# A change to a kernel

A Trainium2 kernel in raw Bass for eight cores. Each change is traced through the code before it is run; then its result is given, and at the end why.

## The inputs

From the reference program:

~~~python
D_MODEL = 1024
BATCH = 1
SEQ = 512
DEPTH = 1
N_META = 16
BLOCK_Q = 128
EPS = 1e-6
ROPE_THETA = 10000.0
ATT_HEADS = 8
Q_LORA = 256
KV_LORA = 128
QK_NOPE = 64
QK_ROPE = 32
V_HEAD = 64
D_ATT = ATT_HEADS * V_HEAD
D_CONV = D_MODEL - D_ATT
CONV_WIDTH = 3
D_MIX = D_ATT + D_CONV
IN_COLS = Q_LORA + KV_LORA + QK_ROPE + 3 * D_CONV
PEER_HEADS = 8
N_KEYS = 128
N_EXPERTS = N_KEYS * N_KEYS
D_KEY = 256
PEER_TOPK = 16
PEER_BLOCK = 64
kernel_name = 'hymba_mla_shortconv_peer_layer'
_drawn_inputs = setup_inputs
def setup_inputs(seed: int = 0) -> dict:
    key = jax.random.key(seed)
    ks = jax.random.split(key, 24)
    f32 = jnp.float32
    def nrm(k, shape, scale):
        return jax.random.normal(k, shape, f32) * scale
    def gain(k, shape):
        return 1.0 + 0.02 * jax.random.normal(k, shape, f32)
    return {
        'x': nrm(ks[0], (BATCH, SEQ, D_MODEL), 1.0),
        'meta_tokens': nrm(ks[1], (N_META, D_MODEL), 1.0),
        'norm1_g': gain(ks[2], (DEPTH, D_MODEL)),
        'w_in': nrm(ks[3], (DEPTH, D_MODEL, IN_COLS), D_MODEL ** -0.5),
        'q_norm_g': gain(ks[4], (DEPTH, Q_LORA)),
        'w_uq': nrm(ks[5], (DEPTH, Q_LORA, ATT_HEADS * (QK_NOPE + QK_ROPE)), Q_LORA ** -0.5),
        'kv_norm_g': gain(ks[6], (DEPTH, KV_LORA)),
        'w_ukv': nrm(ks[7], (DEPTH, KV_LORA, ATT_HEADS * (QK_NOPE + V_HEAD)), KV_LORA ** -0.5),
        'conv_w': nrm(ks[8], (DEPTH, CONV_WIDTH, D_CONV), CONV_WIDTH ** -0.5),
        'conv_b': nrm(ks[9], (DEPTH, D_CONV), 0.01),
        'attn_out_g': gain(ks[10], (DEPTH, D_ATT)),
        'conv_out_g': gain(ks[11], (DEPTH, D_CONV)),
        'w_out': nrm(ks[12], (DEPTH, D_MIX, D_MODEL), D_MIX ** -0.5),
        'norm2_g': gain(ks[13], (DEPTH, D_MODEL)),
        'peer_w_query': nrm(ks[14], (DEPTH, D_MODEL, PEER_HEADS * D_KEY), D_MODEL ** -0.5),
        'peer_keys1': nrm(ks[15], (DEPTH, N_KEYS, D_KEY // 2), (D_KEY // 2) ** -0.5),
        'peer_keys2': nrm(ks[16], (DEPTH, N_KEYS, D_KEY // 2), (D_KEY // 2) ** -0.5),
        'peer_u': nrm(ks[17], (DEPTH, N_EXPERTS, D_MODEL), D_MODEL ** -0.5),
        'peer_v': nrm(ks[18], (DEPTH, N_EXPERTS, D_MODEL), PEER_HEADS ** -0.5),
        'final_g': gain(ks[19], (D_MODEL,)),
    }
def setup_inputs(seed=0):
    import zlib
    import numpy as np
    out = dict(_drawn_inputs(seed))
    spreads = {}
    factors = {'q_norm_g': 3.458,
     'conv_b': 4.998,
     'attn_out_g': 9.913,
     'conv_out_g': 10.423,
     'norm2_g': 9.596,
     'final_g': 8.05}
    for name, (base, spread) in spreads.items():
        noise = np.random.default_rng([zlib.crc32(name.encode()), seed]).standard_normal(out[name].shape)
        drawn = base * np.exp(spread * noise) if base else spread * noise
        out[name] = __import__('jax').numpy.asarray(drawn.astype(out[name].dtype))
    for name, factor in factors.items():
        out[name] = (out[name] * factor).astype(out[name].dtype)
    return out
~~~

## The kernel

This version passes the check below. Parts that the changes do not touch are left out, as marked.

~~~python
from contextlib import ExitStack
import concourse.bass as bass
import numpy as np
from concourse import mybir
CORES = 8
D = 1024
T = 512
META = 16
L = T + META
TOK = T // CORES
HALO = 2
OWN = TOK + HALO
QUAD = 32
KD = D // 128
EPS = 1e-6
HEADS, NOPE, ROPE, VDIM = 8, 64, 32, 64
QL, KVL = 256, 128
DC = 512
CONV_W = 3
NK = 128
TOPK = 16
PAIRS = HEADS // 2
SCALE = float(NOPE + ROPE) ** -0.5
NEG = -3.0e38
MASKED = -1.0e30
KTILES = 5
MT = 64
XPAD = T + 64
HALF_D = D // 2
PART_D = HALF_D // 2
WARM_UP = 4
FIRST = QL + KVL + ROPE
CONV_PARTS = 4
WIDE = 4
NCAND = WIDE * TOPK + (TOPK - WIDE) * 4
VAR_X, VAR_OWN, VAR_HALO, VAR_C, VAR_Q = 0, KTILES, KTILES + 1, KTILES + 2, 2 * KTILES + 2
NVAR = VAR_Q + 1
PART = 8
PARTS = TOPK // PART
ROWS = PAIRS * TOPK
SLOTS = 14
TAIL = 4
WSLOTS = 6
V_G1, V_GQ, V_GKV, V_GA, V_GC, V_G2 = 0, 8, 10, 11, 15, 19
V_CW, V_CB, V_ID = 27, 39, 43
NGAINS = V_ID
V_PAIR, V_IOTA, V_ONE = V_ID + 128, V_ID + 256, V_ID + 384
NSMALL = V_ONE + 1
GROUPS = [(a, a + PART) for a in range(0, ROWS - PART, PART)]
GROUPS += [(ROWS - PART, ROWS - TAIL), (ROWS - TAIL, ROWS)]
def row_at(n):
    return n // TOPK, n % TOPK
def group_at(n):
    first, last = GROUPS[n]
    return first // TOPK, slice(first % TOPK, (last - 1) % TOPK + 1)
def landed(n):
    return 16 * (n // SLOTS + 1)
def build_program(nc):
    f32, f32r, u32 = mybir.dt.float32, mybir.dt.float32r, mybir.dt.uint32
    ALU, ACT, AX = mybir.AluOpType, mybir.ActivationFunctionType, mybir.AxisListType
    def dram(name, shape):
        return nc.dram_tensor(name, shape, f32, kind="ExternalInput").ap()
# ... lines 63 to 72 left out
    y_d = nc.dram_tensor("y", (128, HALF_D), f32, kind="ExternalOutput").ap()
    ctx = ExitStack()
    with ctx:
        def sb(stack, name, shape, dt=f32):
            return stack.enter_context(nc.sbuf_tensor(name, shape, dt))
        small = sb(ctx, "small_t", [128, NSMALL])
        limit = sb(ctx, "limit_t", [128, 2, KTILES])
        ident, pair_sum = small[:, V_ID:V_ID + 128], small[:, V_PAIR:V_PAIR + 128]
# ... lines 81 to 86 left out
        keys = sb(ctx, "keys_t", [128, 2, NK])
        h1 = sb(ctx, "h1", [128, HALF_D])
        hT = sb(ctx, "hT", [128, KD, TOK])
        junk = sb(ctx, "junk", [128, KTILES * 128])
        ss2 = sb(ctx, "ss2", [128, 3])
        table = sb(ctx, "table", [128, 1])
        q_sb = sb(ctx, "q_sb", [128, 2, 128])
        qT = sb(ctx, "qT", [128, 2, 128])
# ... lines 95 to 117 left out
        wq = [sb(ctx, "wq0", [128, KD, DC])]
# ... lines 119 to 169 left out
        Q = [ctx.enter_context(nc.psum_tensor(f"Q{i}", [128, 1024], f32)) for i in range(4)]
        def bank(i, half):
            return Q[i][:, 512 * half:512 * half + 512]
        def across(i):
            return Q[i][:, :].rearrange("p (h n) -> p h n", h=2)[:, :, 0:L // 2]
        meta = slice(MT, MT + META)
        def lat_bank(i):
            return bank(0, 1) if i % 2 else bank(3, 0)
        hT_bank, key_bank = (bank(3, 0), bank(0, 1)), (bank(3, 1), bank(1, 1))
        def halves(columns):
            return columns.rearrange("p (h n) -> p h n", h=2)
        def sem(name):
            return ctx.enter_context(nc.semaphore(name))
        gains_loaded, small_loaded, own_loaded, keys_gain_loaded = (
            sem("gains_loaded"), sem("small_loaded"), sem("own_loaded"), sem("keys_gain_loaded"))
# ... lines 185 to 213 left out
        h1_ready, h1_turned, hT_ready, ss2_ready, ss2_paired, root2_ready, inv2_ready = (
            sem("h1_ready"), sem("h1_turned"), sem("hT_ready"), sem("ss2_ready"), sem("ss2_paired"), sem("root2_ready"), sem("inv2_ready"))
        x2_done = sem("x2_done")
        query_done, query_ready, query_turned, queryT_ready, keys_scored, scores_read = (
            sem("query_done"), sem("query_ready"), sem("query_turned"), sem("queryT_ready"), sem("keys_scored"), sem("scores_read"))
# ... lines 219 to 227 left out
        def _(sp):
# ... lines 229 to 235 left out
            def load_conv(n, h):
                ks = slice(KD // CONV_PARTS * h, KD // CONV_PARTS * (h + 1))
                sp.dma_start(w_conv[n][:, ks, :], wconv_d[n][:, ks, :]).then_inc(wconv_loaded[n][h], 16)
            load_conv(0, 0)
            load_conv(1, 0)
# ... lines 241 to 255 left out
            sp.dma_start(own[:, :], own_d).then_inc(own_loaded, 16)
            sp.dma_start(keys[:, :, :], keys_d).then_inc(keys_gain_loaded, 16)
            sp.dma_start(gain_halves[:, :], gain_d).then_inc(keys_gain_loaded, 16)
            sp.dma_start(wq[0][:, :, :], wq_d[0]).then_inc(wq_loaded[0], 16)
            sp.wait_ge(gates_done, 2)
            for n in range(1, PAIRS):
                sp.dma_start(wq[n][:, :, :], wq_d[n]).then_inc(wq_loaded[n], 16)
            sp.wait_ge(y_ready, 2)
            sp.dma_start(y_d, y_sb[:, :]).then_inc(y_stored, 16)
            sp.wait_ge(y_stored, 16)
        @block.tensor
        def _(pe):
            def parts_of(ap):
                return ap.rearrange("p a b r -> p (a b r)").bitcast(f32)
            def mm(out, lhsT, rhs, start, stop):
                return nc.tensor.matmul(out, lhsT, rhs, start=start, stop=stop)
# ... lines 272 to 299 left out
            last.then_inc(stats_done, 1)
            def conv_cu(ks):
                for k in ks:
                    for n in range(2):
                        pe.wait_ge(wconv_loaded[n][k // (KD // CONV_PARTS)], 16)
                        last = mm(bank(3, 0)[TOK * n:TOK * (n + 1), :], x[:, k, HALO:OWN], w_conv[n][:, k, :], k == 0, k == KD - 1)
                if k == KD - 1:
                    last.then_inc(gates_done, 1)
            def conv_b(ks):
                for k in ks:
                    pe.wait_ge(wconv_loaded[2][k // (KD // CONV_PARTS)], 16)
                    for a in (0, QUAD):
                        mm(bank(3, 1)[a:a + QUAD, :], x[:, k, HALO + a:HALO + a + QUAD], w_conv[2][:, k, :], k == 0, k == KD - 1)
                    for n in range(2):
                        a = TOK + QUAD * n
                        last = mm(bank(3, 1)[a:a + QUAD, :], x[:, k, 0:QUAD], w_conv[n][:, k, :], k == 0, k == KD - 1)
                if k == KD - 1:
                    last.then_inc(gates_done, 1)
            def turn_gates(n):
                pe.wait_ge(gates_taken, n + 1)
                for j in range(4):
                    last = nc.tensor.transpose(bank(3, n)[:, 128 * j:128 * (j + 1)], gates[:, n, 128 * j:128 * (j + 1)], ident)
                last.then_inc(gates_turned, 1)
# ... lines 323 to 328 left out
            for t in range(4):
                last = nc.tensor.transpose(bank(1, 0)[:, 128 * t:128 * (t + 1)], c_nat[:, t, :], ident)
            last.then_inc(c_turned, 1)
            pe.wait_ge(wuq_loaded, 16)
# ... lines 333 to 339 left out
            for t in range(4):
                nc.tensor.transpose(bank(0, 0)[:, 128 * t:128 * (t + 1)], parts_of(k_parts[:, t]), ident)
            nc.tensor.transpose(bank(0, 1)[:, 0:META], c_nat[meta, 4, :], ident[meta, meta])
            nc.tensor.transpose(bank(0, 1)[:, META:2 * META], parts_of(k_parts[meta, 4]), ident[meta, meta]).then_inc(k_turned, 1)
            conv_cu(range(2, 3))
            pe.wait_ge(q_copied, 1)
            for j in range(4):
                last = nc.tensor.transpose(bank(3, 1)[:, TOK * j:TOK * (j + 1)], q_nope[:, 128 * j:128 * (j + 1)], ident[0:TOK, 0:TOK])
            last.then_inc(q_turned, 1)
            conv_cu(range(3, 4))
            pe.wait_ge(wuk_limit_loaded, 32)
            pe.wait_ge(q_nopeT_ready, 1)
            for i in range(PAIRS):
                last = mm(bank(2, 0)[:, 128 * i:128 * (i + 1)], w_uk[:, i, :], q_nopeT[:, i].rearrange("p a t -> p (a t)"), True, True)
            last.then_inc(q_lat_done, 1)
            conv_cu(range(4, 5))
            pe.wait_ge(q_rotated, 1)
            for h in range(HEADS):
                last = nc.tensor.transpose(bank(2, 1)[:, TOK * h:TOK * (h + 1)], parts_of(q_parts[TOK:, h]), ident[TOK:, TOK:])
            last.then_inc(qr_turned, 1)
            def scores(i):
# ... lines 361 to 363 left out
                if i >= 2:
                    pe.wait_ge(max_ready, i - 1)
                cols = slice(128 * i, 128 * (i + 1))
                parts = [slice(n * L // 2, (n + 1) * L // 2) for n in range(2)]
                for n in range(2):
                    mm(bank(i % 2, n)[:, 0:L // 2], q_lat[:, cols], cT[:, parts[n]], True, False)
                if i == 0:
                    pe.wait_ge(q_ropeT_ready, 1)
                for n in range(2):
                    last = mm(bank(i % 2, n)[:, 0:L // 2], q_ropeT[:, cols], k_ropeT[:, parts[n]], False, True)
                last.then_inc(scores_done, 1)
            def turn_probs(i):
                pe.wait_ge(probs_ready, i + 1)
                if i:
                    pe.wait_ge(pT_ready, i)
                else:
                    pe.wait_ge(q_lat_ready, 1)
                for t in range(4):
                    nc.tensor.transpose(bank(2, 0)[:, 128 * t:128 * (t + 1)], probs[:, i % 2, 128 * t:128 * (t + 1)], ident)
                mm(bank(2, 1)[meta, 0:128], probs[:, i % 2, T:L], ident, True, True).then_inc(turned, 1)
            scores(0)
            scores(1)
# ... lines 386 to 396 left out
            for i in range(PAIRS // 2):
                pe.wait_ge(pT_ready, 2 * i + 2)
                if i == 0:
                    pe.wait_ge(z_ready, 1)
                else:
                    pe.wait_ge(max_ready, 3)
                cols = slice(256 * i, 256 * (i + 1))
                for t in range(4):
                    mm(lat_bank(i)[:, 0:256], c_nat[:, t, :], pT[:, t, cols], t == 0, False)
                mm(lat_bank(i)[:, 0:256], c_nat[meta, 4, :], pT_meta[meta, cols], False, True).then_inc(lat_done, 1)
                if i == 0:
                    turn_gates(1)
            def mix_squares(n, to):
                pe.wait_ge(mix_squared, n + 1)
                for a in (0, TOK):
                    last = mm(to[a:a + TOK, 0:1], mixed_sum[:, n, :], ones, True, True)
                last.then_inc(mix_stat, 1)
            def out_conv(js):
                pe.wait_ge(wout_loaded[1], 16)
                pe.wait_ge(mix_ready, 1)
                for j in js:
                    for half in range(2):
                        last = mm(bank(1, 0)[64 * half:64 * half + 64, :], mixed_g[:, 0, j, :], w_out[1][:, j, HALF_D * half:HALF_D * (half + 1)],
                                  j == 0, j == 3)
                if j == 3:
                    last.then_inc(mix_done, 1)
            pe.wait_ge(max_ready, 4)
            out_conv(range(0, 2))
            pe.wait_ge(wuv_loaded, 16)
            pe.wait_ge(lat_ready, PAIRS // 2)
            for h in range(HEADS):
                a = 64 * (h % 2)
                last = mm(bank(0, 0)[a:a + 64, TOK * (h // 2):TOK * (h // 2 + 1)], w_uv[:, VDIM * h:VDIM * (h + 1)],
                          o_lat[:, TOK * h:TOK * (h + 1)], True, True)
            last.then_inc(att_done, 1)
            mix_squares(0, bank(1, 1))
            out_conv(range(2, 4))
            def out_attention(part, js):
                pe.wait_ge(wout_loaded[0], 16)
                pe.wait_ge(mix_ready, 2)
                for j in js:
                    for half in range(2):
                        at = HALF_D * half + PART_D * part
                        last = mm(bank(2, part)[64 * half:64 * half + 64, 0:PART_D], mixed_g[:, 1, j, :], w_out[0][:, j, at:at + PART_D], j == 0, j == 3)
                if j == 3:
                    last.then_inc(mix_done, 1)
            def turn_stream(part):
                pe.wait_ge(h1_ready, part + 1)
                for j in range(2):
                    at = PART_D * part + 128 * j
                    last = nc.tensor.transpose(hT_bank[part][:, 128 * j:128 * (j + 1)], h1[:, at:at + 128], ident)
                last.then_inc(h1_turned, 1)
            out_attention(0, range(0, 2))
            mix_squares(1, bank(3, 1))
            out_attention(0, range(2, 4))
            out_attention(1, range(0, 3))
            turn_stream(0)
            out_attention(1, range(3, 4))
            turned_ks = [a + 2 * part + j for part in range(2) for j in range(2) for a in (0, 4)]
            def query(p, side, ks):
                pe.wait_ge(wq_loaded[p], 16)
                if p:
                    pe.wait_ge(query_ready, 2 * (p - 1) + side + 1)
                for n in ks:
                    k = turned_ks[n]
                    if p == 0:
                        pe.wait_ge(hT_ready, n // 4 + 1)
                    for hh in range(2):
                        at = 256 * hh + 128 * side
                        last = mm(bank(2, side)[64 * hh:64 * hh + 64, 0:128], hT[:, k, :], wq[p][:, k, at:at + 128], n == 0, n == KD - 1)
                if n == KD - 1:
                    last.then_inc(query_done, 1)
            def turn_query(p, side):
                pe.wait_ge(query_ready, 2 * p + side + 1)
                if p == 1:
                    pe.wait_ge(final_ready, 1)
                nc.tensor.transpose(bank(3, 0)[:, 128 * side:128 * (side + 1)], q_sb[:, side, :], ident).then_inc(query_turned, 1)
            def score_keys(p, side):
                pe.wait_ge(queryT_ready, 2 * p + side + 1)
                if p:
                    pe.wait_ge(scores_read, p)
                mm(key_bank[side][:, 0:128], qT[:, side, :], keys[:, side, :], True, True).then_inc(keys_scored, 1)
            def search(p):
                query(p, 0, range(0, KD // 2))
                if p == 0:
                    turn_stream(1)
                    query(p, 1, range(0, KD // 4))
                    pe.wait_ge(ss2_ready, 1)
                    mm(bank(3, 1)[:, 0:1], pair_sum, ss2[:, 0:1], True, True).then_inc(ss2_paired, 1)
                query(p, 0, range(KD // 2, KD))
                query(p, 1, range(KD // 4 if p == 0 else 0, KD // 2))
                pe.wait_ge(keys_gain_loaded, 32)
                turn_query(p, 0)
                query(p, 1, range(KD // 2, 3 * KD // 4))
                score_keys(p, 0)
                query(p, 1, range(3 * KD // 4, KD))
                turn_query(p, 1)
                score_keys(p, 1)
            search(0)
            for k in range(KD):
                for a in (0, TOK):
                    last = mm(Q[0][a:a + TOK, 128 * k:128 * (k + 1)], hT[:, k, :], ident, True, True)
            last.then_inc(x2_done, 1)
            for half in range(2):
                a = 64 * half
                mm(bank(1, 0)[a:a + 64, :], ident[a:a + 64, a:a + 64], h1[a:a + 64, :], True, False)
            pe.wait_ge(keys_gain_loaded, 32)
            mm(bank(3, 0), gain_halves[:, HALF_D:], gain_halves[:, 0:HALF_D], True, True).then_inc(final_spread, 1)
            def keep_warm(cols):
                mm(bank(2, 1)[:, 0:cols], ident, final_gain[:, 0:cols], True, True)
            def add_rows(n):
                for i in range(*GROUPS[n]):
                    pe.wait_ge(diag_ready, i + 1)
                    if i < ROWS - TAIL:
                        pe.wait_ge(row_loaded[i % SLOTS], landed(i))
                    else:
                        pe.wait_ge(tail_loaded[i - ROWS + TAIL], 16)
                    for half in range(2):
                        a = 64 * half
                        at = D + HALF_D * half
                        last = mm(bank(1, 0)[a:a + 64, :], w_diag[:, i % WSLOTS, :], ring[:, i % SLOTS, at:at + HALF_D], False, i == ROWS - 1)
                    last.then_inc(v_added, 1)
            search(1)
            for n in range(len(GROUPS)):
                add_rows(n)
                if n < 2:
                    search(n + 2)
                if n == len(GROUPS) - 2:
                    for _ in range(2):
                        keep_warm(HALF_D)
            pe.wait_ge(out_squared, 1)
            mm(bank(2, 0)[:, 0:1], pair_sum, ss2[:, 1:2], True, True).then_inc(out_paired, 1)
        @block.scalar
        def _(sc):
            def act(to, src, f, **kw):
                return nc.scalar.activation(to, src, f, **kw)
            def bring_table(f):
                act(table[:, :], eps[:, :], f)
# ... lines 535 to 545 left out
            for t in range(KTILES - 1):
                at = (KVL + ROPE) * (t % 3)
                act(junk[:, 128 * t:128 * t + KVL], bank(0, t // 3)[:, at:at + KVL], ACT.Square, accum_out=sums[:, t:t + 1])
            act(junk[MT:, T:T + KVL], bank(2, 1)[MT:, 0:KVL], ACT.Square, accum_out=sums[MT:, KTILES - 1:KTILES]).then_inc(kv_squared, 1)
            sc.wait_ge(var_ready, 1)
            act(root[:, :], var[:, :], ACT.Sqrt).then_inc(root_ready, 1)
            sc.wait_ge(inv_ready, 1)
            act(cqn[:, :], bank(1, 0)[0:TOK, 0:QL], ACT.Copy, scale=inv[0:TOK, VAR_Q:VAR_Q + 1]).then_inc(cqn_ready, 1)
            bring_table(ACT.Exp)
            sc.wait_ge(gains_loaded, 16)
            sc.wait_ge(cq_turned, 1)
            for j in range(2):
                last = act(cqT[:, j, :], bank(3, 1)[:, TOK * j:TOK * (j + 1)], ACT.Copy, scale=small[:, V_GQ + j:V_GQ + j + 1])
            last.then_inc(cqT_ready, 1)
            sc.wait_ge(c_turned, 1)
            act(cT[:, 0:T], bank(1, 0), ACT.Copy).then_inc(cT_ready, 1)
            sc.wait_ge(q_done, 1)
            act(q_nope[:, :], bank(2, 0)[0:TOK, :], ACT.Copy).then_inc(q_copied, 1)
            sc.wait_ge(q_turned, 1)
            for a in range(2):
                rows = slice(NOPE * a, NOPE * (a + 1))
                last = act(q_nopeT[rows, :, a, :], bank(3, 1)[rows, 0:PAIRS * TOK].rearrange("p (i t) -> p i t", t=TOK), ACT.Copy)
            last.then_inc(q_nopeT_ready, 1)
            sc.wait_ge(q_rope_ready, 1)
            act(q_parts[TOK:, :, 0], q_rot[TOK:, 2].unsqueeze(2).broadcast_to([TOK, HEADS, 2, ROPE]), ACT.Copy).then_inc(q_high_ready, 1)
            def take_gates(n):
                sc.wait_ge(gates_done, n + 1)
                act(gates[:, n, :], bank(3, n), ACT.Copy, scale=inv[:, VAR_OWN + n:VAR_OWN + n + 1]).then_inc(gates_taken, 1)
            sc.wait_ge(q_lat_done, 1)
            act(q_lat[:, :], bank(2, 0), ACT.Copy, scale=small[:, V_GKV:V_GKV + 1]).then_inc(q_lat_ready, 1)
            def exponentiate(i):
                sc.wait_ge(max_ready, i + 1)
                if i >= 2:
                    sc.wait_ge(turned, i - 1)
                act(probs[:, i % 2], shifted[:, i % 2], ACT.Exp, bias=row_neg[:, i:i + 1], scale=SCALE,
                    accum_out=row_sum[:, i:i + 1]).then_inc(exp_ready, 1)
            def copy_turned(i):
                sc.wait_ge(turned, i + 1)
                act(pT[:, :, 128 * i:128 * (i + 1)], bank(2, 0).rearrange("p (j q) -> p j q", j=4), ACT.Copy)
                act(pT_meta[meta, 128 * i:128 * (i + 1)], bank(2, 1)[meta, 0:128], ACT.Copy).then_inc(pT_ready, 1)
            exponentiate(0)
            exponentiate(1)
            take_gates(0)
            copy_turned(0)
            exponentiate(2)
            copy_turned(1)
            exponentiate(3)
            bring_table(ACT.Sqrt)
            copy_turned(2)
            take_gates(1)
            copy_turned(3)
            for i in range(PAIRS // 2):
                sc.wait_ge(lat_done, i + 1)
                act(o_lat[:, 256 * i:256 * (i + 1)], lat_bank(i)[:, 0:256], ACT.Copy, scale=small[:, V_GKV:V_GKV + 1]).then_inc(lat_ready, 1)
            for n in range(2):
                if n:
                    sc.wait_ge(mix_ready, 2)
                    act(mixed_sq[:, 1], bank(0, 0)[:, 0:4 * TOK].rearrange("p (j t) -> p j t", j=4), ACT.Square).then_inc(att_squared, 1)
                sc.wait_ge(mix_var, n + 1)
                act(stat_m[:, n, 1:2], stat_m[:, n, 0:1], ACT.Sqrt).then_inc(mix_root, 1)
            sc.wait_ge(h1_ready, 2)
            act(junk[:, 0:HALF_D], h1[:, :], ACT.Square, accum_out=ss2[:, 0:1]).then_inc(ss2_ready, 1)
            sc.wait_ge(ss2_paired, 1)
            sc.wait_ge(constants_set, 1)
            act(ss2[:, 2:3], bank(3, 1)[:, 0:1], ACT.Sqrt, bias=eps[:, :], scale=1.0 / D).then_inc(root2_ready, 1)
            def take_query(p):
                for side in range(2):
                    n = 2 * p + side
                    sc.wait_ge(query_done, n + 1)
                    if n == 0:
                        sc.wait_ge(inv2_ready, 1)
                    if p:
                        sc.wait_ge(query_turned, n - 1)
                    act(q_sb[:, side, :], bank(2, side)[:, 0:128], ACT.Copy, scale=ss2[:, 2:3]).then_inc(query_ready, 1)
                    sc.wait_ge(query_turned, n + 1)
                    if p:
                        sc.wait_ge(keys_scored, n - 1)
                    act(qT[:, side, :], bank(3, 0)[:, 128 * side:128 * (side + 1)], ACT.Copy).then_inc(queryT_ready, 1)
            def gate_of(p):
                sc.wait_ge(chosen, PARTS * (p + 1))
                act(gate[:, p, :], best[:, p, :], ACT.Exp, bias=neg_best[:, p:p + 1], accum_out=gate_sum[:, p:p + 1]).then_inc(gate_exp, 1)
            def gelu_of(n):
                p, part = group_at(n)
                sc.wait_ge(part_dotted, n + 1)
                act(acts[:, p, part], dots[:, p, part], ACT.Gelu_apprx_tanh, scale=ss2[:, 2:3]).then_inc(gelu_ready, 1)
            def diag_of(n):
                sc.wait_ge(weight_ready, n + 1)
                for i in range(*GROUPS[n]):
                    p, j = row_at(i)
                    if i >= WSLOTS:
                        sc.wait_ge(v_added, i - WSLOTS + 1)
                    act(w_diag[:, i % WSLOTS, :], stacked_ident, ACT.Copy, scale=weight[:, p, j:j + 1]).then_inc(diag_ready, 1)
            take_query(0)
            sc.wait_ge(final_spread, 1)
            act(final_gain[:, :], bank(3, 0), ACT.Copy).then_inc(final_ready, 1)
            gate_of(0)
            take_query(1)
            for n in range(len(GROUPS)):
                gelu_of(n)
                diag_of(n)
                if n < 2:
                    take_query(n + 2)
                if n < 3:
                    gate_of(n + 1)
            bring_table(ACT.Sqrt)
            sc.wait_ge(v_added, ROWS)
            act(junk[:, 0:HALF_D], bank(1, 0), ACT.Square, accum_out=ss2[:, 1:2]).then_inc(out_squared, 1)
            sc.wait_ge(out_paired, 1)
            act(ss2[:, 0:1], bank(2, 0)[:, 0:1], ACT.Sqrt, bias=eps[:, :], scale=1.0 / D).then_inc(out_root, 1)
            sc.wait_ge(out_inv, 1)
            act(y_sb[:, PART_D:], y_gained[:, PART_D:], ACT.Copy, scale=ss2[:, 2:3]).then_inc(y_ready, 1)
        @block.gpsimd
        def _(pool):
            for n in range(ROWS - TAIL):
                p, j = row_at(n)
                if n == 0:
                    pool.wait_ge(top_chosen, 1)
                elif n == 1 or j % PART == 0:
                    pool.wait_ge(chosen, n // PART + 1)
                if n >= SLOTS:
                    pool.wait_ge(v_added, n - SLOTS + 1)
                nc.gpsimd.indirect_dma_start(ring[:, n % SLOTS, :], None, experts_d,
                                             bass.IndirectOffsetOnAxis(ap=expert[:, p, j:j + 1], axis=0)).then_inc(row_loaded[n % SLOTS], 16)
            halves_d = experts_d.rearrange("e (h d) -> (e h) d", h=2)
            pool.wait_ge(halves_ready, 1)
            for h in range(2):
                for i in range(TAIL):
                    n = ROWS - TAIL + i
                    if h == 0:
                        pool.wait_ge(v_added, n - SLOTS + 1)
                    nc.gpsimd.indirect_dma_start(ring[:, n % SLOTS, D * h:D * (h + 1)], None, halves_d,
                                                 bass.IndirectOffsetOnAxis(ap=half_row[:, h, i:i + 1], axis=0)).then_inc(
                                                     tail_loaded[i] if h else row_loaded[n % SLOTS], 16)
        @block.vector
        def _(dve):
            steps = [0]
            V = nc.vector
            def chain(ins):
                steps[0] += 1
                ins.then_inc(dve_step, 1)
                dve.wait_ge(dve_step, steps[0])
            def vec(at, j=0):
                return small[:, at + j:at + j + 1]
            V.memset(eps[:, :], EPS).then_inc(constants_set, 1)
            V.memset(junk[:, 0:512], 0.0).then_inc(constants_set, 1)
# ... lines 691 to 697 left out
            for k in range(KD):
                dve.wait_ge(sq_ready, k + 1)
                V.tensor_scalar(x[:, k, 0:L], x[:, k, 0:L], vec(V_G1, k), None, ALU.mult).then_inc(x_ready, 1)
                if k:
                    if k >= 2:
                        dve.wait_ge(sq_added, k - 1)
                    last = V.tensor_tensor(total[:, 0:L], sq[:, 0] if k == 1 else total[:, 0:L], sq[:, k % 2], ALU.add)
                    last.then_inc(sq_added if k < KD - 1 else total_ready, 1)
            dve.wait_ge(stats_done, 1)
            chain(V.tensor_scalar(var[:, 0:VAR_C], bank(1, 1)[:, 0:VAR_C], 1.0 / D, EPS, ALU.mult, ALU.add))
            chain(V.tensor_scalar(eps_var[:, :], var[:, 0:KTILES + 1], EPS, None, ALU.mult))
            dve.wait_ge(cq_squared, 1)
            dve.wait_ge(kv_squared, 1)
# ... lines 711 to 716 left out
            HR = ROPE // 2
            raw_keys = [(slice(0, 128), 0, 3, bank(0, 0)), (slice(0, 128), 3, 4, bank(0, 1)), (slice(MT, 128), 4, 5, bank(2, 1))]
            for p, a, b, src in raw_keys:
                src = src[p, 0:(KVL + ROPE) * (b - a)].rearrange("p (t f) -> p t f", f=KVL + ROPE)[:, :, 0:KVL]
# ... lines 721 to 740 left out
            def block_keys(tiles):
                for t in tiles:
                    n = 128 if t < KTILES - 1 else META
                    chain(V.tensor_scalar(mask[:, 128 * t:128 * t + n], iota[:, 0:n], limit[:, 0, t:t + 1], MASKED, ALU.is_gt, ALU.mult))
                    last = V.scalar_tensor_tensor(mask[:, 128 * t:128 * t + n], iota[:, 0:n], limit[:, 1, t:t + 1], mask[:, 128 * t:128 * t + n],
                                                  ALU.is_lt, ALU.mult)
                chain(last)
# ... lines 748 to 760 left out
            def maximum(i):
                dve.wait_ge(scores_done, i + 1)
                if i >= 2:
                    dve.wait_ge(exp_ready, i - 1)
                chain(V.tensor_tensor_reduce(out=halves(shifted[:, i % 2]), in0=across(i % 2), in1=halves(mask[:, :]), scale=1.0, scalar=NEG,
                                             op0=ALU.add, op1=ALU.max, accum_out=row_max[:, i:i + 1]))
                V.tensor_scalar(row_neg[:, i:i + 1], row_max[:, i:i + 1], -SCALE, None, ALU.mult).then_inc(max_ready, 1)
            def normalise(i):
                dve.wait_ge(exp_ready, i + 1)
                chain(V.reciprocal(row_inv[:, i:i + 1], row_sum[:, i:i + 1]))
                V.tensor_scalar(probs[:, i % 2], probs[:, i % 2], row_inv[:, i:i + 1], None, ALU.mult).then_inc(probs_ready, 1)
            maximum(0)
            maximum(1)
# ... lines 774 to 795 left out
            chain(V.tensor_tensor(zT[:, :, 0:HALO], z_c[:, :, 0:HALO], bcu[:, :, TOK + QUAD:TOK + QUAD + HALO], ALU.mult))
            def over_halo(at):
                return small[:, at:at + 4].unsqueeze(2).broadcast_to([128, 4, HALO])
            for n in range(CONV_W):
                last = V.tensor_tensor(first_taps[:, n], zT[:, :, n:n + HALO], over_halo(V_CW + 4 * n), ALU.mult)
# ... lines 801 to 805 left out
            def add_squares(n):
                V.tensor_reduce(mixed_sum[:, n, :], mixed_sq[:, n].rearrange("p j t -> p t j"), AX.X, ALU.add).then_inc(mix_squared, 1)
            def with_gain(n, src, gain):
                V.tensor_tensor(mixed_g[:, n], src, small[:, gain:gain + 4].unsqueeze(2).broadcast_to([128, 4, TOK]), ALU.mult).then_inc(mix_ready, 1)
# ... lines 810 to 813 left out
            def mix(n, stat_bank):
                dve.wait_ge(mix_stat, n + 1)
                V.tensor_scalar(stat_m[:, n, 0:1], stat_bank[:, 0:1], 1.0 / DC, EPS, ALU.mult, ALU.add).then_inc(mix_var, 1)
                dve.wait_ge(mix_root, n + 1)
                chain(V.reciprocal(stat_m[:, n, 2:3], stat_m[:, n, 1:2]))
# ... lines 819 to 827 left out
            for part in range(2):
                dve.wait_ge(mix_done, part + 2)
                at = slice(PART_D * part, PART_D * (part + 1))
                V.scalar_tensor_tensor(h1[:, at], bank(2, part)[:, 0:PART_D], stat_m[:, 1, 2:3], h1[:, at], ALU.mult, ALU.add).then_inc(h1_ready, 1)
                dve.wait_ge(h1_turned, part + 1)
                js = slice(2 * part, 2 * part + 2)
                hT_k = hT[:, :, :].rearrange("p (a j) t -> p j a t", a=2)[:, js]
                g2_k = small[:, V_G2:V_G2 + KD].rearrange("p (a j) -> p j a", a=2)[:, js].unsqueeze(3).broadcast_to([128, 2, 2, TOK])
                V.tensor_tensor(hT_k, hT_bank[part][:, 0:PART_D].rearrange("p (j a t) -> p j a t", j=2, a=2), g2_k, ALU.mult).then_inc(hT_ready, 1)
            dve.wait_ge(root2_ready, 1)
            steps[0] += 1
            V.reciprocal(ss2[:, 2:3], ss2[:, 2:3]).then_inc(inv2_ready, 1)
            steps[0] -= 1
            def next8(values, vals, idx):
                chain(V.max(vals, values))
                return V.max_index(idx, vals, values)
            def look_up(p, part, n, rank, known=0):
                ranks = iota[:, 0:n].unsqueeze(1).unsqueeze(1).broadcast_to([128, PART, 2, n])
                chain(V.tensor_tensor(hit[:, :, :, 0:n], rank.unsqueeze(3).broadcast_to([128, PART, 2, n]), ranks, ALU.is_equal))
                chain(V.tensor_tensor(hit[:, :, :, 0:n], hit[:, :, :, 0:n], topi_f[:, :, 0:n].unsqueeze(1).broadcast_to([128, PART, 2, n]), ALU.mult))
                with nc.allow_low_precision(reason="whole numbers below NK * NK, of which all but two terms are zero"):
                    V.tensor_reduce(expert[:, p, part.start + known:part.stop], hit[:, known:, :, 0:n], AX.XY, ALU.add).then_inc(chosen, 1)
            def pair_up(to, a, b):
                shape = [128, a.shape[1], b.shape[1]]
                return V.tensor_tensor(to, a.unsqueeze(2).broadcast_to(shape), b.unsqueeze(1).broadcast_to(shape), ALU.add)
            def choose(p):
                first, others = slice(0, PART), slice(PART, TOPK)
                for side in range(2):
                    dve.wait_ge(keys_scored, 2 * p + side + 1)
                    last = next8(key_bank[side][:, 0:128], topv[:, side, first], topi[:, side, first])
                pair_up(cand[:, 0:PART * PART].rearrange("p (a b) -> p a b", a=PART), topv[:, 0, first], topv[:, 1, first])
                V.tensor_scalar(topi_f[:, 0, first], topi[:, 0, first], float(NK), None, ALU.mult)
                chain(last)
                if p == 0:
                    with nc.allow_low_precision(reason="whole numbers below NK * NK"):
                        V.scalar_tensor_tensor(expert[:, p, 0:1], topi[:, 0, 0:1], float(NK), topi[:, 1, 0:1], ALU.mult, ALU.add).then_inc(top_chosen, 1)
                chain(V.tensor_copy(topi_f[:, 1, first], topi[:, 1, first]))
                chain(next8(cand[:, 0:PART * PART], best[:, p, first], flat[:, :]))
                V.tensor_scalar(digit[:, 0], flat[:, :], 3, None, ALU.logical_shift_right)
                chain(V.tensor_scalar(digit[:, 1], flat[:, :], 7, None, ALU.bitwise_and))
                look_up(p, first, PART, digit[:, 0:2].rearrange("p s k -> p k s"), 1 if p == 0 else 0)
                V.tensor_scalar(neg_best[:, p:p + 1], best[:, p, 0:1], -1.0, None, ALU.mult)
                for side in range(2):
                    last = V.match_replace(rest[:, side, :], topv[:, side, first], key_bank[side][:, 0:128], NEG)
                chain(last)
                dve.sem_inc(scores_read, 1)
                for side in range(2):
                    last = next8(rest[:, side, :], topv[:, side, others], topi[:, side, others])
                pair_up(cand[:, 0:WIDE * TOPK].rearrange("p (a b) -> p a b", a=WIDE), topv[:, 0, 0:WIDE], topv[:, 1])
                chain(last)
                V.tensor_scalar(topi_f[:, 0, others], topi[:, 0, others], float(NK), None, ALU.mult)
                V.tensor_copy(topi_f[:, 1, others], topi[:, 1, others])
                chain(pair_up(cand[:, WIDE * TOPK:].rearrange("p (a b) -> p a b", b=4), topv[:, 0, WIDE:], topv[:, 1, 0:4]))
                chain(V.match_replace(cand2[:, :], best[:, p, first], cand[:, :], NEG))
                chain(next8(cand2[:, :], best[:, p, others], flat[:, :]))
                V.tensor_scalar(digit[:, 0], flat[:, :], 2, None, ALU.logical_shift_right)
                V.tensor_scalar(digit[:, 1], flat[:, :], 4, None, ALU.logical_shift_right)
                V.tensor_scalar(digit[:, 2], flat[:, :], 12, None, ALU.bitwise_and)
                V.tensor_scalar(digit[:, 3], flat[:, :], 3, None, ALU.bitwise_and)
                chain(V.tensor_scalar(digit[:, 4], flat[:, :], TOPK * WIDE, None, ALU.bitwise_and))
                V.scalar_tensor_tensor(pos[:, :, 0], digit[:, 0], -12.0, digit[:, 1], ALU.add, ALU.max)
                chain(V.scalar_tensor_tensor(pos[:, :, 1], digit[:, 4], 0.0, digit[:, 2], ALU.is_equal, ALU.mult))
                chain(V.tensor_tensor(pos[:, :, 1], pos[:, :, 1], digit[:, 3], ALU.add))
                look_up(p, others, TOPK, pos[:, :, :])
            def invert_gate(p):
                dve.wait_ge(gate_exp, p + 1)
                chain(V.reciprocal(gate_inv[:, p:p + 1], gate_sum[:, p:p + 1]))
            def dot_rows(n):
                first, last = GROUPS[n]
                for i in range(first, last):
                    p, j = row_at(i)
                    dve.wait_ge(row_loaded[i % SLOTS], landed(i))
                    V.tensor_tensor_reduce(out=ring[:, i % SLOTS, 0:D], in0=ring[:, i % SLOTS, 0:D], in1=Q[0][:, :], scale=1.0, scalar=0.0,
                                           op0=ALU.mult, op1=ALU.add, accum_out=dots[:, p, j:j + 1]).then_inc(u_dotted, 1)
                dve.wait_ge(u_dotted, last)
                dve.sem_inc(part_dotted, 1)
            def weigh(n):
                p, part = group_at(n)
                dve.wait_ge(gelu_ready, n + 1)
                V.scalar_tensor_tensor(weight[:, p, part], acts[:, p, part], gate_inv[:, p:p + 1], gate[:, p, part],
                                       ALU.mult, ALU.mult).then_inc(weight_ready, 1)
            choose(0)
            dve.wait_ge(x2_done, 1)
            for n in range(len(GROUPS)):
                dot_rows(n)
                if n in (0, 2, 4, 6):
                    invert_gate(n // 2)
                weigh(n)
                if n < 3:
                    choose(n + 1)
                if n == 2:
                    dve.wait_ge(chosen, PARTS * PAIRS)
                    chain(V.tensor_scalar(half_row[:, 0, :], expert[:, PAIRS - 1, TOPK - TAIL:], 1, None, ALU.logical_shift_left))
                    V.tensor_scalar(half_row[:, 1, :], half_row[:, 0, :], 1, None, ALU.bitwise_or).then_inc(halves_ready, 1)
            dve.wait_ge(out_squared, 1)
            V.tensor_tensor(y_gained[:, :], bank(1, 0), final_gain[:, :], ALU.mult)
            dve.wait_ge(out_root, 1)
            V.reciprocal(ss2[:, 2:3], ss2[:, 0:1]).then_inc(out_inv, 1)
            dve.wait_ge(out_inv, 1)
            V.tensor_scalar(y_sb[:, 0:PART_D], y_gained[:, 0:PART_D], ss2[:, 2:3], None, ALU.mult).then_inc(y_ready, 1)
def _rope_table(position):
    inv = (1.0 / (np.float32(10000.0) ** (np.arange(0, ROPE, 2, dtype=np.float32) / np.float32(ROPE)))).astype(np.float32)
    angle = position.astype(np.float32)[..., None] * inv
    cos, sin = np.cos(angle), np.sin(angle)
    return np.stack([np.concatenate([cos, cos], -1), np.concatenate([-sin, sin], -1)], -2).astype(np.float32)
def _lay_out(x, meta_tokens, norm1_g, w_in, q_norm_g, w_uq, kv_norm_g, w_ukv, conv_w, conv_b, attn_out_g, conv_out_g,
             w_out, norm2_g, peer_w_query, peer_keys1, peer_keys2, peer_u, peer_v, final_g):
    c = np.ascontiguousarray
    def columns(g):
        return g.reshape(-1, 128).T
    def by_k(w):
        return c(w.reshape(-1, 128, w.shape[-1]).transpose(1, 0, 2))
    def split(rows):
        return c(rows.reshape(-1, 2, HALF_D).transpose(1, 0, 2).reshape(-1, HALF_D))
    wi = w_in[0]
    o3 = QL + KVL + ROPE
    bcu = [wi[:, o3 + n * DC:o3 + (n + 1) * DC] for n in range(3)]
    q = w_uq[0].reshape(QL, HEADS, NOPE + ROPE)
    kv = w_ukv[0].reshape(KVL, HEADS, NOPE + VDIM)
    p = np.arange(128)
    constants = [np.eye(128), (p[:, None] % TOK == p[None, :] % TOK), np.tile(p, (128, 1)), np.ones((128, 1))]
    small = np.concatenate([columns(norm1_g[0]), columns(q_norm_g[0]), columns(kv_norm_g[0]), columns(attn_out_g[0]), columns(conv_out_g[0]),
                            columns(norm2_g[0]), columns(conv_w[0].reshape(-1)), columns(conv_b[0])]
                           + [a.astype(np.float32) for a in constants], 1)
    seq = np.concatenate([meta_tokens, x[0]], 0)
    shared = {
        "small": c(small),
        "final_gain": c(np.concatenate([final_g.reshape(2, HALF_D), (p[None, :] // TOK == np.arange(2)[:, None]).astype(np.float32)], 1)),
        "w_first": by_k(wi[:, :o3]),
        "w_uq": by_k(np.concatenate([q[:, :, :NOPE].reshape(QL, -1), q[:, :, NOPE:].reshape(QL, -1)], 1)),
# ... lines 958 to 961 left out
        "w_query": np.stack([by_k(peer_w_query[0][:, DC * n:DC * (n + 1)]) for n in range(PAIRS)]),
        "keys": c(np.stack([peer_keys1[0].T, peer_keys2[0].T], 1)),
        "experts": c(np.concatenate([peer_u[0], peer_v[0]], 1)),
    }
    maps = []
    for core in range(CORES):
        at = META + TOK * core
        order = (at - HALO + np.arange(L)) % L
        key_pos = np.concatenate([order[:T], np.zeros(MT, int), order[T:], np.zeros(128 - MT - META, int)])
        places = np.stack([HALO + p % TOK, np.full(128, L - (at - HALO))], 1)
        maps.append(shared | {
            "x_cols": c(seq[order].T.reshape(KD, 128, L).transpose(1, 0, 2)),
            "own_split": split(seq[at:at + TOK]),
            "limit": (places[:, :, None] - 128 * np.arange(KTILES)).astype(np.float32),
            "rope_k": c(_rope_table(key_pos).reshape(KTILES, 128, 2, ROPE).transpose(1, 0, 2, 3)),
            "rope_q": _rope_table(at + np.arange(TOK)),
        })
    return maps
def kernel(**inputs):
    import concourse.bacc as bacc
    from concourse.bass_utils import run_bass_kernel_spmd
    maps = _lay_out(**{n: np.asarray(a) for n, a in inputs.items()})
    nc = bacc.Bacc("TRN2", target_bir_lowering=False, num_devices=1)
    build_program(nc)
    result = run_bass_kernel_spmd(nc, maps, core_ids=list(range(CORES)))
    y = np.stack([r["y"] for r in result.results])
    return np.ascontiguousarray(y.reshape(CORES, 2, TOK, HALF_D).transpose(0, 2, 1, 3).reshape(1, T, D))
~~~

## The check

Each version is built for the chip and then run in the instruction-level simulator with its race detector on. The run must end, and the outputs must be finite and agree with the reference within bounds. A version can fail by a data race, a semaphore race, a deadlock, NaN or inf, wrong values, a read of memory that it has not written, or a refusal by the build. The simulator fills memory that was never written with NaN and refuses most reads of bytes that still belong to an earlier tile. The race detector takes semaphore waits and drains, with what follows from them, as order. Queue order serves between TensorE's matmuls and transposes, except in the row-tile case below; on another engine it does not order a compute instruction's write after an earlier compute instruction's read, whatever the distance. It also counts as data races, when nothing orders them, two engines on one PSUM bank and 32-partition quadrant, reads included; two matmuls from different row tiles of one tiling mode into one bank and quadrant; and two Pool instructions in which different Q7 cores both read or both write the same 16 partitions, the cores being counted from each operand's start partition. A wait on an engine's compute instruction covers its earlier compute instructions. Most reads of SBUF or PSUM bytes last written under another tensor's name are refused, padding included.

## Change 1, to the kernel above

~~~diff
--- before.py
+++ after.py
@@ -453,45 +453,43 @@
             turn_stream(0)
             out_attention(1, range(3, 4))
             turned_ks = [a + 2 * part + j for part in range(2) for j in range(2) for a in (0, 4)]
-            def query(p, side, ks):
+            def query(p, ns):
                 pe.wait_ge(wq_loaded[p], 16)
                 if p:
-                    pe.wait_ge(query_ready, 2 * (p - 1) + side + 1)
-                for n in ks:
+                    pe.wait_ge(query_ready, 2 * p)
+                for n in ns:
                     k = turned_ks[n]
                     if p == 0:
                         pe.wait_ge(hT_ready, n // 4 + 1)
                     for hh in range(2):
-                        at = 256 * hh + 128 * side
-                        last = mm(bank(2, side)[64 * hh:64 * hh + 64, 0:128], hT[:, k, :], wq[p][:, k, at:at + 128], n == 0, n == KD - 1)
+                        last = mm(bank(2, 0)[64 * hh:64 * hh + 64, 0:256], hT[:, k, :], wq[p][:, k, 256 * hh:256 * (hh + 1)], n == 0, n == KD - 1)
                 if n == KD - 1:
                     last.then_inc(query_done, 1)
-            def turn_query(p, side):
-                pe.wait_ge(query_ready, 2 * p + side + 1)
+            def turn_query(p):
+                pe.wait_ge(query_ready, 2 * p + 2)
                 if p == 1:
                     pe.wait_ge(final_ready, 1)
-                nc.tensor.transpose(bank(3, 0)[:, 128 * side:128 * (side + 1)], q_sb[:, side, :], ident).then_inc(query_turned, 1)
-            def score_keys(p, side):
-                pe.wait_ge(queryT_ready, 2 * p + side + 1)
+                for side in range(2):
+                    last = nc.tensor.transpose(bank(3, 0)[:, 128 * side:128 * (side + 1)], q_sb[:, side, :], ident)
+                last.then_inc(query_turned, 1)
+            def score_keys(p):
+                pe.wait_ge(keys_gain_loaded, 32)
+                pe.wait_ge(queryT_ready, 2 * p + 2)
                 if p:
                     pe.wait_ge(scores_read, p)
-                mm(key_bank[side][:, 0:128], qT[:, side, :], keys[:, side, :], True, True).then_inc(keys_scored, 1)
+                for side in range(2):
+                    mm(key_bank[side][:, 0:128], qT[:, side, :], keys[:, side, :], True, True).then_inc(keys_scored, 1)
             def search(p):
-                query(p, 0, range(0, KD // 2))
+                query(p, range(0, KD // 4))
                 if p == 0:
                     turn_stream(1)
-                    query(p, 1, range(0, KD // 4))
+                query(p, range(KD // 4, KD // 2))
+                if p == 0:
                     pe.wait_ge(ss2_ready, 1)
                     mm(bank(3, 1)[:, 0:1], pair_sum, ss2[:, 0:1], True, True).then_inc(ss2_paired, 1)
-                query(p, 0, range(KD // 2, KD))
-                query(p, 1, range(KD // 4 if p == 0 else 0, KD // 2))
-                pe.wait_ge(keys_gain_loaded, 32)
-                turn_query(p, 0)
-                query(p, 1, range(KD // 2, 3 * KD // 4))
-                score_keys(p, 0)
-                query(p, 1, range(3 * KD // 4, KD))
-                turn_query(p, 1)
-                score_keys(p, 1)
+                query(p, range(KD // 2, KD))
+                turn_query(p)
+                score_keys(p)
             search(0)
             for k in range(KD):
                 for a in (0, TOK):
@@ -609,18 +607,19 @@
             sc.wait_ge(constants_set, 1)
             act(ss2[:, 2:3], bank(3, 1)[:, 0:1], ACT.Sqrt, bias=eps[:, :], scale=1.0 / D).then_inc(root2_ready, 1)
             def take_query(p):
-                for side in range(2):
-                    n = 2 * p + side
-                    sc.wait_ge(query_done, n + 1)
-                    if n == 0:
-                        sc.wait_ge(inv2_ready, 1)
-                    if p:
-                        sc.wait_ge(query_turned, n - 1)
-                    act(q_sb[:, side, :], bank(2, side)[:, 0:128], ACT.Copy, scale=ss2[:, 2:3]).then_inc(query_ready, 1)
-                    sc.wait_ge(query_turned, n + 1)
-                    if p:
-                        sc.wait_ge(keys_scored, n - 1)
-                    act(qT[:, side, :], bank(3, 0)[:, 128 * side:128 * (side + 1)], ACT.Copy).then_inc(queryT_ready, 1)
+                sides = slice(0, 1) if p == 0 else slice(0, 2)
+                columns = slice(0, 128 * sides.stop)
+                sc.wait_ge(query_done, p + 1)
+                if p == 0:
+                    sc.wait_ge(inv2_ready, 1)
+                else:
+                    sc.wait_ge(query_turned, p)
+                act(q_sb[:, sides, :], bank(2, 0)[:, columns].rearrange("p (s n) -> p s n", n=128), ACT.Copy,
+                    scale=ss2[:, 2:3]).then_inc(query_ready, sides.stop)
+                sc.wait_ge(query_turned, p + 1)
+                if p:
+                    sc.wait_ge(keys_scored, 2 * p)
+                act(qT[:, sides, :], bank(3, 0)[:, columns].rearrange("p (s n) -> p s n", n=128), ACT.Copy).then_inc(queryT_ready, sides.stop)
             def gate_of(p):
                 sc.wait_ge(chosen, PARTS * (p + 1))
                 act(gate[:, p, :], best[:, p, :], ACT.Exp, bias=neg_best[:, p:p + 1], accum_out=gate_sum[:, p:p + 1]).then_inc(gate_exp, 1)
@@ -906,6 +905,11 @@
                 dve.wait_ge(gelu_ready, n + 1)
                 V.scalar_tensor_tensor(weight[:, p, part], acts[:, p, part], gate_inv[:, p:p + 1], gate[:, p, part],
                                        ALU.mult, ALU.mult).then_inc(weight_ready, 1)
+            dve.wait_ge(query_done, 1)
+            dve.wait_ge(inv2_ready, 1)
+            V.tensor_scalar(q_sb[:, 1, :], bank(2, 0)[:, 128:256], ss2[:, 2:3], None, ALU.mult).then_inc(query_ready, 1)
+            dve.wait_ge(query_turned, 1)
+            V.tensor_copy(qT[:, 1, :], bank(3, 0)[:, 128:256]).then_inc(queryT_ready, 1)
             choose(0)
             dve.wait_ge(x2_done, 1)
             for n in range(len(GROUPS)):
~~~

### Trace

1. Hunks in order.
 - PE `query(p, ns)`: one 256-column group per pair in `bank(2, 0)`, replacing one 128-column group per side in `bank(2, 0)` and `bank(2, 1)`; `query_done` now counts once per pair, and the wait is `query_ready >= 2 * p`.
 - PE `turn_query(p)`: two transposes into `bank(3, 0)`, with one `query_turned` increment per pair.
 - PE `score_keys(p)`: waits `keys_gain_loaded` and `queryT_ready >= 2 * p + 2`, then runs two matmuls.
 - PE `search(p)`: new order of the pieces.
 - ScalarE `take_query(p)`: for p = 0 only side 0; for p >= 1 both sides in one instruction, with increments of 2.
 - VectorE: before `choose(0)`, two new instructions that take side 1 of pair 0 out of `bank(2, 0)` and `bank(3, 0)`.

2. Do the `query` shapes hold? For hh = 0 the output is partitions 0:64, columns 0:256 of `bank(2, 0)`; hh = 1 takes partitions 64:128. The right operand is `wq[p][:, k, 0:256]` or `256:512`, inside DC = 512. Columns 0:128 of each half are side 0 and 128:256 are side 1, as in the old `at = 256 * hh + 128 * side`. The output uses 1 KiB per partition of one bank. The two open groups (hh = 0 and 1) are in different quadrants, and the Trainium skill's PSUM page says groups in different quadrants of one bank are independent, so each `n == 0` start clears only its own bits. This closes.

3. Does `search(0)` make progress? `query(0, 0..1)` waits `hT_ready >= 1`. `turn_stream(1)` waits `h1_ready >= 2` and writes `bank(0, 1)`. n = 2, 3 still need only `hT_ready >= 1`. The pair sum then goes to `bank(3, 1)` after `ss2_ready`, and n = 4..7 wait `hT_ready >= 2`. VectorE supplies both `hT_ready` increments before it reaches any new wait: its sequence is the part loop, `root2_ready`, the reciprocal with `inv2_ready`, and then the added lines. ScalarE supplies `root2_ready` from `ss2_paired`, which PE issued before n = 4. No cycle appears.

4. Semaphore counts for p = 0. After n = 7, `query_done` = 1. ScalarE adds 1 to `query_ready` and VectorE adds 1; PE waits for 2, so both are needed and neither alone can meet it. `query_turned` becomes 1 and frees both engines. `queryT_ready` receives 1 + 1, and PE waits for 2. `keys_scored` rises to 2, and `choose(0)` waits 1 and 2.

5. Counts for p = 1 and p = 3. At p = 1 PE waits `query_ready >= 2` before overwriting `bank(2, 0)`; ScalarE waits `query_done >= 2` and `query_turned >= 1`, adds 2 (total 4), and PE waits for 4. ScalarE then waits `query_turned >= 2` and `keys_scored >= 2`, and `queryT_ready` becomes 4. At p = 3 the totals are 8 and 8, with `query_done` = 4. The wait for `scores_read >= p` stays before the key matmuls. No mixed increments can satisfy a wait early, since PE passes each stage only at the full even total.

6. Who orders the rewrites across pairs? `q_sb[:, 1, :]` is written by VectorE for p = 0 and by ScalarE for p = 1. The ScalarE write waits `query_turned >= 1`, which PE gives after `query_ready >= 2`, so it follows the VectorE write and the transpose's read. `qT[:, 1, :]` is covered likewise by `keys_scored >= 2`. The `final_spread` matmul into `bank(3, 0)` follows `score_keys(0)`, whose `queryT_ready >= 2` covers both readers of that bank. The scalar `ss2[:, 2:3]` is read by VectorE after `dve.wait_ge(inv2_ready, 1)`, which covers its own reciprocal. These places close.

7. Are the two readers of `bank(2, 0)` in pair 0 ordered? ScalarE runs
 `sc.wait_ge(query_done, p + 1)` and `sc.wait_ge(inv2_ready, 1)`, then `act(q_sb[:, sides, :], bank(2, 0)[:, columns]...` with columns 0:128, partitions 0:128.
 VectorE runs `dve.wait_ge(query_done, 1)` and `dve.wait_ge(inv2_ready, 1)`, then `V.tensor_scalar(q_sb[:, 1, :], bank(2, 0)[:, 128:256], ...)`, partitions 0:128.
 Both wait for the same two values. `inv2_ready` comes from VectorE's reciprocal, which precedes both reads and orders neither against the other. ScalarE's `query_ready` increment is awaited by PE alone, and VectorE waits on no ScalarE event between its reciprocal and this read. In the other direction ScalarE waits on nothing that follows the VectorE read until `query_turned`, which comes after its own read.

8. Do disjoint columns save it? Columns 0:128 are bytes 0:512 and columns 128:256 are bytes 512:1024 of one 2 KiB bank, and both instructions span all four quadrants. The PSUM page of the Trainium skill states that ScalarE-read with VectorE-read on one bank and quadrant collides, even with disjoint columns. The check counts two engines on one bank and 32-partition quadrant as a data race, reads included. The old code had no such overlap here, since only ScalarE read these query banks. The suspicion stands.

9. The second place is `bank(3, 0)`. After `query_turned` = 1 ScalarE copies `bank(3, 0)[:, 0:128]` into `qT[:, 0]`, and VectorE copies `bank(3, 0)[:, 128:256]` into `qT[:, 1]`. Both are freed by the same increment, with no wait between them. It is the same fault again.

10. Remaining operands. The VectorE additions read one PSUM tensor and write SBUF in fp32, with a `[P, 1]` scalar; this is legal. The ScalarE output `q_sb[:, 0:1, :]` has shape [128, 1, 128] against a rearranged source [128, 1, 128]; for p >= 1 both are [128, 2, 128]. `keys` is protected by the moved `keys_gain_loaded` wait before its first use in `score_keys(0)`. The unseen lines do not bear on the two pairs of reads.

11. Weighing. The arithmetic, the counts and the cross-pair reuse are sound, so neither wrong order of values nor a deadlock is forecast. The unordered ScalarE and VectorE reads of `bank(2, 0)` are met first, and those of `bank(3, 0)` follow. Both are freed by common events, so they lack order on every schedule. The forecast is a data race through a PSUM bank conflict, first at `bank(2, 0)`.

Verdict before the run: it fails with a data race (chance of passing: 3 in 100).

### Result

The version failed with a data race.

~~~text
PsumBankConflict: PSUM bank conflict (core 0): DVE READ(Q2) and the earlier Activation READ(Q2) both use PSUM bank 4, partitions 0-31, and nothing orders them: the earlier instruction is Activation instruction #49 and engine DVE is only synchronized with Activation instructions through #48.
Prior Instruction I-940 : ACT Activation wait:S[inv2_ready]>=1 out=[dt.float32@q_sb_set:[[256, 128], [1, 128]]] in=[dt.float32@Q2_set:[[1024, 128], [1, 128]], 0, dt.float32@ss2_set+2:[[3, 128], [1, 1]], 0] func=ActivationFunctionType.Copy  update:S[query_ready]++1
Current Instruction I-1599 : DVE TensorScalarPtr wait:S[inv2_ready]>=1 out=[dt.float32@q_sb_set+128:[[256, 128], [1, 128]]] in=[dt.float32@Q2_set+128:[[1024, 128], [1, 128]], dt.float32@ss2_set+2:[[3, 128], [1, 1]]] op0=AluOpType.mult reverse0=False op1=AluOpType.bypass reverse1=False apply_transpose=False is_tensor_scalar_addr=False is_scalar_tensor_tensor=False is_tensor_tensor_scan=False negate_second_output=False  update:S[query_ready]++1
  F
~~~

## Trying a fix

Steps 7 to 9 found it: I-940 is ScalarE's read and I-1599 VectorE's read of `bank(2, 0)` (Q2, PSUM bank 4). VectorE must wait for ScalarE's `query_ready` increment there, and for its `queryT_ready` increment at `bank(3, 0)`; both counts already exist.

~~~diff
--- before.py
+++ after.py
@@ -906,8 +906,8 @@
                 V.scalar_tensor_tensor(weight[:, p, part], acts[:, p, part], gate_inv[:, p:p + 1], gate[:, p, part],
                                        ALU.mult, ALU.mult).then_inc(weight_ready, 1)
-            dve.wait_ge(query_done, 1)
+            dve.wait_ge(query_ready, 1)
             dve.wait_ge(inv2_ready, 1)
             V.tensor_scalar(q_sb[:, 1, :], bank(2, 0)[:, 128:256], ss2[:, 2:3], None, ALU.mult).then_inc(query_ready, 1)
-            dve.wait_ge(query_turned, 1)
+            dve.wait_ge(queryT_ready, 1)
             V.tensor_copy(qT[:, 1, :], bank(3, 0)[:, 128:256]).then_inc(queryT_ready, 1)
             choose(0)
~~~

Each VectorE read now follows ScalarE's completed read. ScalarE alone can supply the first count; VectorE's own increment comes after its wait, and PE still needs 2. ScalarE's later additions of 2 follow PE's stage, so neither an early pass nor a cycle appears. The `query_done` and `query_turned` orders carry through ScalarE's waits. The remaining risk is a conflict that the first message hid, which looks small. Chance of passing: 93 in 100.

The patched version passed the check.

The run confirms that the two added orders together pass the check; no run tested either wait alone, and the patched version was not run on a chip. The patch cures the fault: VectorE's read follows ScalarE's in `bank(2, 0)` and in `bank(3, 0)`. It gives up the overlap of the two engines' reads of these banks in pair 0 but keeps the split and the 256-column groups.

## Why change 1 failed

The rule that decides the case is in the check: two engines on one PSUM bank and quadrant need an order, reads included. Before the change ScalarE alone read the query sums and their transposes.

A chip would probably be harmed too (not run). The Trainium skill's PSUM page gives ScalarE-read against VectorE-read in one bank and quadrant, disjoint columns included, as `PSUM_COLLISION`, with colliding readers mostly getting wrong data, when the accesses overlap, and common release makes overlap likely.

The trace in hindsight. Step 7 decided it, and step 8 supplied the bank rule; the message confirms the pair in `bank(2, 0)`.

Recounted: `query_ready` totals 2, 4 and 8 after pairs 0, 1 and 3; 256 fp32 columns are 1 KiB; Q2's first half is bank 4.

Step 9's second fault, both engines on `bank(3, 0)` after `query_turned` = 1, follows from the code, but no run reported it. The patched version orders that pair too, so its pass does not test it alone. It keeps the 256-column groups and the counts of steps 4 and 5, and its pass bears them out. Steps 7 to 9 rest on printed lines.

To carry over. When a change splits the evacuation of one PSUM bank between ScalarE and VectorE, check that a semaphore wait or a drain, or what follows from them, orders the two reads wherever they share a 32-partition quadrant; disjoint columns do not make them safe, and waits for a common producer do not order them.
